# A change to a kernel

A Trainium2 kernel in Tile. Each change is traced through the code before it is run; then its result is given, and at the end why.

## The reference

~~~python
import numpy as np
def setup_inputs():
    batch, seq, dim = 32, 512, 1024
    return {
        "x": np.random.randn(batch, seq, dim).astype(np.float32),
        "eps": 1e-5,
    }
def reference(x: np.ndarray, eps: float) -> np.ndarray:
    mean = np.mean(x, axis=-1, keepdims=True)
    var = np.var(x, axis=-1, keepdims=True)
    return ((x - mean) / np.sqrt(var + eps)).astype(np.float32)
import numpy as _np_drawn
_drawn = setup_inputs
def setup_inputs():
    _np_drawn.random.seed(194170406)
    return _drawn()
~~~

## The kernel

This version passes the check below.

~~~python
from contextlib import ExitStack
import concourse.bass as bass
import concourse.tile as tile
from concourse import bass_utils, mybir
from concourse._compat import with_exitstack
@with_exitstack
def kernel_body(
    ctx: ExitStack,
    tc: tile.TileContext,
    x: bass.AP,
    eps: bass.AP,
    out: bass.AP,
):
    nc = tc.nc
    P = nc.NUM_PARTITIONS
    eps_val = float(eps) if not isinstance(eps, bass.AP) else 1e-5
    x2 = x.flatten_outer_dims()
    o2 = out.flatten_outer_dims()
    N, D = x2.shape
    BN_MAX = nc.vector.BN_STATS_FMAX
    assert D % BN_MAX == 0
    NSUB = D // BN_MAX
    K = 4
    rows_per_tile = P * K
    assert N % rows_per_tile == 0
    ntiles = N // rows_per_tile
    xin = ctx.enter_context(tc.tile_pool(name="xin", bufs=6))
    yout = ctx.enter_context(tc.tile_pool(name="yout", bufs=6))
    st = ctx.enter_context(tc.tile_pool(name="st", bufs=4))
    fdt = mybir.dt.float32
    AF = mybir.ActivationFunctionType
    ALU = mybir.AluOpType
    for t in range(ntiles):
        rows = slice(t * rows_per_tile, (t + 1) * rows_per_tile)
        xt = xin.tile([P, K, D], fdt)
        nc.sync.dma_start(out=xt, in_=x2[rows].rearrange("(p k) d -> p k d", p=P))
        stats = st.tile([P, K, NSUB, 6], fdt)
        mv = st.tile([P, K, 2], fdt)
        for k in range(K):
            for s in range(NSUB):
                nc.vector.bn_stats(
                    out=stats[:, k, s, :],
                    in_=xt[:, k, s * BN_MAX : (s + 1) * BN_MAX],
                )
            nc.vector.bn_aggr(out=mv[:, k, :], in_=stats[:, k, :, :])
        negmean = st.tile([P, K], fdt)
        nc.vector.tensor_scalar_mul(out=negmean, in0=mv[:, :, 0], scalar1=-1.0)
        vpe = st.tile([P, K], fdt)
        nc.vector.tensor_scalar(
            out=vpe, in0=mv[:, :, 1], scalar1=eps_val, scalar2=None, op0=ALU.add
        )
        ivar = st.tile([P, K], fdt)
        nc.vector.reciprocal(out=ivar, in_=vpe)
        rstd = st.tile([P, K], fdt)
        nc.scalar.activation(out=rstd, in_=ivar, func=AF.Sqrt, bias=0.0, scale=1.0)
        nmr = st.tile([P, K], fdt)
        nc.gpsimd.tensor_mul(out=nmr, in0=negmean, in1=rstd)
        yt = yout.tile([P, K, D], fdt)
        for k in range(K):
            nc.scalar.activation(
                out=yt[:, k, :],
                in_=xt[:, k, :],
                func=AF.Identity,
                bias=nmr[:, k : k + 1],
                scale=rstd[:, k : k + 1],
            )
        dst = o2[rows].rearrange("(p k) d -> p k d", p=P)
        nc.scalar.dma_start(out=dst, in_=yt)
_INS = ['x', 'eps']
_OUTS = [((32, 512, 1024), 'float32')]
_NUMBERS = {'eps': 1e-05}
def kernel(**inputs):
    import numpy as _np
    import concourse.bacc as _bacc
    import concourse.tile as _tile
    from concourse import mybir as _mybir
    from concourse.bass_utils import run_bass_kernel_spmd as _run
    nc = _bacc.Bacc("TRN2", target_bir_lowering=False, num_devices=1)
    arrays, args = {}, []
    for name in _INS:
        if name in _NUMBERS:
            args.append(_NUMBERS[name])
            continue
        a = _np.ascontiguousarray(inputs[name])
        if a.dtype.kind in "iu":
            a = a.astype(_np.int64)
        arrays[f"in_{name}_dram"] = a
        args.append(nc.dram_tensor(f"in_{name}_dram", a.shape, _mybir.dt.from_np(a.dtype), kind="ExternalInput").ap())
    for i, (shape, dtype) in enumerate(_OUTS):
        dt = _mybir.dt.from_np(_np.dtype(dtype))
        args.append(nc.dram_tensor(f"out_{i}_dram", shape, dt, kind="ExternalOutput").ap())
    with _tile.TileContext(nc) as tc:
        kernel_body(tc, *args)
    r = _run(nc, [arrays], core_ids=[0])
    got = tuple(r.results[0][f"out_{i}_dram"] for i in range(len(_OUTS)))
    return got[0]
~~~

## The check

Each version is built for the chip and then run in the instruction-level simulator with its race detector on. The run must end, and the outputs must be finite and agree with the reference within bounds. A version can fail by a data race, a semaphore race, a deadlock, NaN or inf, wrong values, a read of memory that it has not written, or a refusal by the build. The simulator fills memory that was never written with NaN and refuses most reads of bytes that still belong to an earlier tile. Tile gives a tile its slot at its first write; tiles of one tag take their slots in the order in which the code first writes them, while other ready work may be reordered; a deadlock over slots is found when the kernel is built. The race detector takes semaphore waits and drains, with what follows from them, as order. Queue order serves between TensorE's matmuls and transposes, except in the row-tile case below; on another engine it does not order a compute instruction's write after an earlier compute instruction's read, whatever the distance. It also counts as data races, when nothing orders them, two engines on one PSUM bank and 32-partition quadrant, reads included; two matmuls from different row tiles of one tiling mode into one bank and quadrant; and two Pool instructions in which different Q7 cores both read or both write the same 16 partitions, the cores being counted from each operand's start partition. A wait on an engine's compute instruction covers its earlier compute instructions. Most reads of SBUF or PSUM bytes last written under another tensor's name are refused, padding included.

## Change 1, to the kernel above

~~~diff
--- before.py
+++ after.py
@@ -3,6 +3,8 @@
 import concourse.tile as tile
 from concourse import bass_utils, mybir
 from concourse._compat import with_exitstack
+TILES = (4, 6, 10, 10, 10, 10, 10, 10, 10, 10, 10, 10, 10, 6, 2)
+SLOT, SLOTS = 10, 5
 @with_exitstack
 def kernel_body(
     ctx: ExitStack,
@@ -18,54 +20,147 @@
     o2 = out.flatten_outer_dims()
     N, D = x2.shape
     BN_MAX = nc.vector.BN_STATS_FMAX
-    assert D % BN_MAX == 0
     NSUB = D // BN_MAX
-    K = 4
-    rows_per_tile = P * K
-    assert N % rows_per_tile == 0
-    ntiles = N // rows_per_tile
-    xin = ctx.enter_context(tc.tile_pool(name="xin", bufs=6))
-    yout = ctx.enter_context(tc.tile_pool(name="yout", bufs=6))
-    st = ctx.enter_context(tc.tile_pool(name="st", bufs=4))
+    H = 2 * NSUB
+    assert sum(TILES) * P == N
     fdt = mybir.dt.float32
     AF = mybir.ActivationFunctionType
     ALU = mybir.AluOpType
-    for t in range(ntiles):
-        rows = slice(t * rows_per_tile, (t + 1) * rows_per_tile)
-        xt = xin.tile([P, K, D], fdt)
-        nc.sync.dma_start(out=xt, in_=x2[rows].rearrange("(p k) d -> p k d", p=P))
-        stats = st.tile([P, K, NSUB, 6], fdt)
-        mv = st.tile([P, K, 2], fdt)
+    def sbuf(name, shape):
+        return ctx.enter_context(nc.sbuf_tensor(name, shape, fdt))
+    plan, row, pos = [], 0, 0
+    for K in TILES:
+        at = pos % (SLOT * SLOTS)
+        plan.append((K, row, at, at // SLOT))
+        row += K
+        pos += K
+    ctx.enter_context(tc.tile_critical(no_gpsimd_drain=True))
+    ring = sbuf("ring", [P, SLOT * SLOTS, D])
+    stats = sbuf("stats", [P, SLOT * SLOTS, NSUB, 6])
+    half = sbuf("half", [P, SLOT, 2])
+    dev = sbuf("dev", [P, SLOT, H])
+    ss, nmean, std, rstd, nmr = (
+        sbuf(n, [P, 2, SLOT]) for n in ("ss", "nmean", "std", "rstd", "nmr")
+    )
+    eps_t = sbuf("eps_t", [P, 1])
+    power = sbuf("power", [P, SLOT])
+    sem = nc.alloc_semaphore
+    places = sorted({(at, K) for K, row, at, slot in plan})
+    landed = {p: sem(f"landed_{p[0]}_{p[1]}") for p in places}
+    stored = {p: sem(f"stored_{p[0]}_{p[1]}") for p in places}
+    taken, pool, act = sem("taken"), sem("pool"), sem("act")
+    def rows_of(a, row, K):
+        return a[row * P : (row + K) * P].rearrange("(p k) d -> p k d", p=P)
+    owner, wait = {}, []
+    count = {p: 0 for p in places}
+    for t, (K, row, at, slot) in enumerate(plan):
+        gone = sorted({owner[r] for r in range(at, at + K) if r in owner})
+        for g in gone:
+            p = plan[g][2], plan[g][0]
+            if g == gone[-1]:
+                break
+            nc.sync.wait_ge(stored[p], 16 * sum(1 for q in plan[: g + 1] if (q[2], q[0]) == p))
+        dma = nc.sync.dma_start(out=ring[:, at : at + K, :], in_=rows_of(x2, row, K))
+        if gone:
+            p = plan[gone[-1]][2], plan[gone[-1]][0]
+            n = sum(1 for q in plan[: gone[-1] + 1] if (q[2], q[0]) == p)
+            dma._wait_ge(stored[p], 16 * n)
+        dma.then_inc(landed[at, K], 16)
+        owner.update((r, t) for r in range(at, at + K))
+    def statistics(K, at):
         for k in range(K):
             for s in range(NSUB):
-                nc.vector.bn_stats(
-                    out=stats[:, k, s, :],
-                    in_=xt[:, k, s * BN_MAX : (s + 1) * BN_MAX],
+                i = nc.vector.bn_stats(
+                    out=stats[:, at + k, s, :],
+                    in_=ring[:, at + k, s * BN_MAX : (s + 1) * BN_MAX],
                 )
-            nc.vector.bn_aggr(out=mv[:, k, :], in_=stats[:, k, :, :])
-        negmean = st.tile([P, K], fdt)
-        nc.vector.tensor_scalar_mul(out=negmean, in0=mv[:, :, 0], scalar1=-1.0)
-        vpe = st.tile([P, K], fdt)
-        nc.vector.tensor_scalar(
-            out=vpe, in0=mv[:, :, 1], scalar1=eps_val, scalar2=None, op0=ALU.add
+                if k == 0 and s == 0:
+                    i._wait_ge(landed[at, K], 16)
+                if k == 0 and s == 1:
+                    i.then_inc(landed[at, K], -16)
+                if k == K - 1 and s == NSUB - 1:
+                    i.then_inc(taken, 1)
+    for K, row, at, slot in plan:
+        statistics(K, at)
+    npool, after_std, ready = 0, [], []
+    def gp(i, own=None, other=None):
+        nonlocal npool
+        if other is not None:
+            i._wait_ge(*other)
+        elif own:
+            i._wait_ge(pool, own)
+        i.then_inc(pool, 1)
+        npool += 1
+        return npool
+    g = nc.gpsimd
+    gp(g.memset(eps_t[:], eps_val))
+    gp(g.memset(power[:], -1.0))
+    for t, (K, row, at, slot) in enumerate(plan):
+        b = t % 2
+        parts = stats[:, at : at + K].rearrange("p g s (h c) -> p g (s h) c", h=2)
+        mean4, m2 = parts[:, :, :, 1], parts[:, :, :, 2]
+        nm, d, h = nmean[:, b, :K], dev[:, :K], half[:, :K]
+        n = gp(
+            g.tensor_tensor(out=h, in0=mean4[:, :, 0:2], in1=mean4[:, :, 2:4], op=ALU.add),
+            other=(taken, t + 1),
         )
-        ivar = st.tile([P, K], fdt)
-        nc.vector.reciprocal(out=ivar, in_=vpe)
-        rstd = st.tile([P, K], fdt)
-        nc.scalar.activation(out=rstd, in_=ivar, func=AF.Sqrt, bias=0.0, scale=1.0)
-        nmr = st.tile([P, K], fdt)
-        nc.gpsimd.tensor_mul(out=nmr, in0=negmean, in1=rstd)
-        yt = yout.tile([P, K, D], fdt)
+        n = gp(g.tensor_tensor(out=nm, in0=h[:, :, 0], in1=h[:, :, 1], op=ALU.add), n)
+        n = gp(
+            g.tensor_scalar(out=nm, in0=nm, scalar1=-1.0 / H, scalar2=None, op0=ALU.mult), n
+        )
+        n = gp(
+            g.tensor_tensor(
+                out=d, in0=mean4, in1=nm.unsqueeze(2).to_broadcast([P, K, H]), op=ALU.add
+            ),
+            n,
+        )
+        n = gp(g.tensor_mul(out=d, in0=d, in1=d), n)
+        n = gp(
+            g.tensor_scalar(
+                out=d, in0=d, scalar1=float(D // H), scalar2=None, op0=ALU.mult
+            ),
+            n,
+        )
+        n = gp(g.tensor_tensor(out=d, in0=d, in1=m2, op=ALU.add), n)
+        n = gp(g.tensor_tensor(out=h, in0=d[:, :, 0:2], in1=d[:, :, 2:4], op=ALU.add), n)
+        n = gp(
+            g.tensor_tensor(out=ss[:, b, :K], in0=h[:, :, 0], in1=h[:, :, 1], op=ALU.add), n
+        )
+        after_std.append(n)
+        n = gp(
+            g.tensor_tensor(
+                out=rstd[:, b, :K], in0=std[:, b, :K], in1=power[:, :K], op=ALU.pow
+            ),
+            other=(act, row + t + 1),
+        )
+        ready.append(
+            gp(g.tensor_mul(out=nmr[:, b, :K], in0=nm, in1=rstd[:, b, :K]), n)
+        )
+    for t, (K, row, at, slot) in enumerate(plan):
+        b = t % 2
+        nc.scalar.activation(
+            out=std[:, b, :K],
+            in_=ss[:, b, :K],
+            func=AF.Sqrt,
+            bias=eps_t[:],
+            scale=1.0 / D,
+        )._wait_ge(pool, after_std[t]).then_inc(act, 1)
         for k in range(K):
-            nc.scalar.activation(
-                out=yt[:, k, :],
-                in_=xt[:, k, :],
+            i = nc.scalar.activation(
+                out=ring[:, at + k, :],
+                in_=ring[:, at + k, :],
                 func=AF.Identity,
-                bias=nmr[:, k : k + 1],
-                scale=rstd[:, k : k + 1],
-            )
-        dst = o2[rows].rearrange("(p k) d -> p k d", p=P)
-        nc.scalar.dma_start(out=dst, in_=yt)
+                bias=nmr[:, b, k : k + 1],
+                scale=rstd[:, b, k : k + 1],
+            ).then_inc(act, 1)
+            if k == 0:
+                i._wait_ge(pool, ready[t])
+        nc.scalar.dma_start(
+            out=rows_of(o2, row, K), in_=ring[:, at : at + K, :]
+        )._wait_ge(act, row + K + t + 1).then_inc(stored[at, K], 16)
+    for p in places:
+        n = sum(1 for q in plan if (q[2], q[0]) == p)
+        nc.sync.wait_ge(stored[p], 16 * n)
 _INS = ['x', 'eps']
 _OUTS = [((32, 512, 1024), 'float32')]
 _NUMBERS = {'eps': 1e-05}
~~~

### Trace

1. The diff, hunk by hunk.
- Hunk 1: constants `TILES` (15 tiles), `SLOT, SLOTS = 10, 5`.
- Hunk 2, setup: pools `xin`, `yout`, `st` go; one `tile_critical` section with raw SBUF tensors `ring`, `stats`, `half`, `dev`, `ss`, `nmean`, `std`, `rstd`, `nmr`, `eps_t`, `power`; semaphores `landed[p]`, `stored[p]`, `taken`, `pool`, `act`. Tile's generated waits go with the pools.
- Loads: SP DMAs into `ring`, waiting on `stored`, adding 16 to `landed`.
- `statistics`: `bn_stats` only, waits on `landed`, adds -16 to it, adds 1 to `taken`; `bn_aggr` is removed.
- GpSimd chain: mean, sum of squares, `pow`, `nmr`.
- ScalarE: Sqrt, in-place Identity on `ring`, store DMA; final SP waits on `stored`. No PSUM.

2. The plan. 4+6+11×10+6+2 = 128 and 128×128 = 16384 = N. (at, K): t0 (0,4), t1 (4,6), t2 (10,10), t3 (20,10), t4 (30,10), t5 (40,10), t6 (0,10), t7 (10,10), t8 (20,10), t9 (30,10), t10 (40,10), t11 (0,10), t12 (10,10), t13 (20,6), t14 (26,2). No tile crosses row 50. Nine places give 18+3 = 21 semaphores.

3. Space per partition. `ring` 50×4096 = 204800; `stats` 50×2×6×4 = 2400; `half` 80; `dev` 160; five tensors of 80 = 400; `eps_t` 4; `power` 40. The total is 207884 bytes, or 208032 with each rounded up to 32. The Trainium skill, "SBUF — State Buffer", leaves about 208 KiB = 212992 after the descriptor scratch. It fits with under 5 KiB to spare.

4. Does a load overwrite `ring` rows still being stored? t6 has `gone` = {0,1}: a standalone wait `stored[(0,4)] >= 16`, and the DMA waits `stored[(4,6)] >= 16`. t7 waits `stored[(10,10)] >= 16` (t2). t11 waits `stored[(0,10)] >= 16` (t6). t12 waits `stored[(10,10)] >= 32` (t7). t13 and t14 both have owner t8 and wait `stored[(20,10)] >= 32`. If the second store of a place cannot start before its own load, which waited for the first 16, each count has one meaning. The last waits are 48 for (10,10), 32 for the other four K=10 places, 16 for the rest.

5. `act` counts. Each tile adds 1+K, so `row + t` increments precede tile t. The Sqrt of t2 makes 10+2+1 = 13, and `other=(act, row + t + 1)` asks for 13. The store of t2 waits `row + K + t + 1` = 23, the last Identity. For t14: 126+14+1 = 141 and 143. Both match.

6. `ring` between engines. The first Identity waits `pool >= ready[t]`. That chain starts with `other=(taken, t + 1)`, raised by the last `bn_stats` of the tile, which covers the earlier ones and follows the `landed` wait. So the in-place write comes after the load and after VectorE's reads.

7. GpSimd scratch. Every operation but two waits on its predecessor's `pool` count. The first exception writes `half` at t+1 waiting only on `taken`; its last reader is the `ss` add of tile t. The `pow` of tile t waited on the Sqrt, which waited `after_std[t]`, the count of that add, so the overwrite is ordered. The second exception is `pow`: it overwrites `rstd[:, b]`, read by the Identities of t-2, and `act >= row + t + 1` covers them; the `nmr` write follows it by `pool >= n`. `std[:, b]` is rewritten by Sqrt t after `after_std[t]`, later than the `pow` of t-2. `nmean[:, b]` is rewritten by the second operation, whose own-count wait covers the `nmr` product of t-2. `eps_t` and `power` are counts 1 and 2, below `after_std[0]` = 11. All operands are SBUF from partition 0, so each Q7 core stays on its own 16 partitions.

8. Values. H = 4 groups of D//H = 256. The code takes each `bn_stats` record as two triples with the mean at index 1 and the sum of squared deviations at index 2; the Trainium skill does not say what the layout is. On that reading `nm` = -mean, `ss` = Σ(M2 + 256·(mean_i - mean)²), `std` = sqrt(ss/D + eps), `rstd` = std^-1, which is the reference. On `ALU.pow` for GpSimd the Trainium skill does not say either; no finding is drawn.

9. `landed`, first use. For t2, the DMA takes `landed[10,10]` from 0 to 16, the `bn_stats` with k=0, s=0 waits for 16, and the next one carries `i.then_inc(landed[at, K], -16)`. That update fires when the instruction completes, after the wait in front of it has passed. Is it before t7's load increments? t7's load waits on t2's store, which follows `act`, `pool` and `taken >= 3`, and that covers the decrement. Increment and decrement are ordered.

10. `landed`, second use. t7's first `bn_stats` waits `landed[10,10] >= 16` again, the same value that t2's load produced. What orders the decrement before this wait? VectorE's only waits are on `landed`. Loads t3, t4 and t5 have empty `gone` and carry no wait. Load t6 waits on the stores of t0 and t1, which cover VectorE up to `taken` = 2, the end of t1. The decrement belongs to t2, so no wait that VectorE has passed covers it. What remains is queue position, about 100 instructions, and the check grants queue order to TensorE; elsewhere it takes waits and drains. The Trainium skill, "VectorE: DVE Perf Modes", warns that the per-operation DRAIN is a start-to-start gap and not a visibility fence. By the check's order, the wait at t7 can be met by t2's 16 or by t7's 16.

11. The same gap recurs. At t8 VectorE's knowledge reaches the end of t2, and the decrement of `landed[20,10]` is in t3. At t11 it reaches t5, and the decrement of `landed[0,10]` is in t6. At t9, t10 and t12 it is likewise one tile short. t0 to t6, t13 and t14 use their place for the first time and are unaffected.

12. Legality of the update. The Trainium skill, "Trainium Kernel Development and Optimization", gives increments of 16 for DMAs and 1 for compute. A -16 from VectorE departs from that, but what the builder does with it is not in the printed lines, so it stays a risk only.

13. Deadlock? SP waits on stores, stores on `act`, `act` on `pool`, `pool` on `taken` and on the Sqrt of the same tile, `taken` on loads. Each load waits only on a store of an earlier tile, so no cycle forms.

14. Weighing. Space, counts and data ordering close on printed lines. A refusal of the -16 update or of `pow` would come first but rests on the builder. The finding that the code shows is structural: a reused `landed` wait at the fixed value 16, with a decrement that no wait orders before it, first at t7 on `landed[10,10]`. In actual timing the decrement lands long before, so values would be right and a pass is possible if the detector accepts same-queue order for semaphore updates. The forecast is a semaphore race.

Verdict before the run: it fails with a semaphore race (chance of passing: 30 in 100).

### Result

The version failed with a semaphore race.

~~~text
SemaphoreRace: DVE (I-193) waits for semaphore $103 landed_10_10 >= 16 but is not ordered after DVE (I-94) (decremented it to 0), which can make it false again: on hardware the wait may pass before that, after it, or never.
~~~

## Trying a fix

Step 10 found this fault: I-193 is the t7 wait on `landed_10_10 >= 16`, I-94 the -16 of t2. A repair needs rising counts without decrements; `statistics` serves every tile, so one edit also mends the places of step 11.

~~~diff
--- before.py
+++ after.py
@@ -76,7 +76,6 @@
                 )
                 if k == 0 and s == 0:
-                    i._wait_ge(landed[at, K], 16)
-                if k == 0 and s == 1:
-                    i.then_inc(landed[at, K], -16)
+                    count[at, K] += 1
+                    i._wait_ge(landed[at, K], 16 * count[at, K])
                 if k == K - 1 and s == NSUB - 1:
                     i.then_inc(taken, 1)
~~~

The n-th use of a place now waits for 16n, at most 48 on `landed_10_10`. A reload starts only after the earlier store, which follows the earlier wait, so its increments cannot disturb that wait. `count` already starts at 0 for every place and nothing else uses it. No space is added. The remaining risk is a second fault, in the `pool` chain, `pow` or the values, hidden by the first. Chance of passing: 86 in 100.

The patched version passed the check.

The run confirms that rising counts remove the semaphore race at each reused place, and that the `pool` chain, `pow` and the values, left open in the forecast, pass in the simulator; the patched version was not run on a chip. The patch cures the fault: it removes the update that could make a wait false. It adds no wait and gives up only the reset to 0, so `landed` ends non-zero. The try said that a repair needs rising counts; that is too strong, since a wait that orders each decrement before the next wait on its semaphore would also meet the rule.

## Why change 1 failed

The rule comes from the message and the check: a compute instruction's decrement that comes before a wait in the code, and can make that wait false again, must be ordered before it by a wait or drain; an earlier position on VectorE's queue does not count as that order. Before the change, Tile generated the semaphores.

Harm on a chip is unsettled: the Trainium skill, "PSUM — Partial Sum Buffer", calls VectorE's queue strict FIFO, with updates firing at completion; whether one can trail that far was not run.

The trace in hindsight. Step 10 decided it, naming the semaphore, tile 2's decrement and tile 7's wait.

Step 7 is false in "Every operation but two waits on its predecessor's `pool` count": the two `memset` calls carry no wait either. Nothing followed from it.

Step 6 is too broad in "So the in-place write comes after the load": it rests on the `landed` wait, which by step 10 an earlier tile's 16 can meet at a reused place. For those tiles the order after the load was not assured before the patch, so step 14's "data ordering close on printed lines" is too broad as well.

Step 8 guessed the `bn_stats` layout and left `ALU.pow` open; both are unchanged in the patched version, whose pass settles them for the simulator. Step 12's doubt is settled for the build: the message shows the decrement executed. Step 14's "lands long before" was a guess, not run on a chip; its doubt about queue order is answered, since the detector refuses it here. The repeats listed in step 11, tiles 8 to 12, go with the decrement.

To carry over. When a hand-synchronised change lowers a semaphore on a compute instruction and later waits on it for a count that the value before the decrement already met, look for a wait or drain that orders the decrement before the later wait; distance on VectorE's queue does not satisfy the check. A rising count per reuse needs no reset.
